# Projection-stage startup waits split by producer, and ScalarE table sets preloaded in the projection and convolution stages

A Trainium2 kernel in raw Bass, reviewed for correctness before it was run.

## The reference

~~~python
import math
import jax, jax.numpy as jnp
from jax import lax
import numpy as np
D_MODEL = 1024
BATCH = 1
SEQ = 2048
DEPTH = 1
N_META = 16
MLA_HEADS = 4
QK_NOPE_DIM = 128
QK_ROPE_DIM = 64
QK_HEAD_DIM = QK_NOPE_DIM + QK_ROPE_DIM
V_HEAD_DIM = 128
Q_LORA_RANK = 256
KV_LORA_RANK = 256
ROPE_THETA = 10000.0
Q_BLOCK = 128
DN_HEADS = 4
DN_HEAD_DIM = 128
DN_WIDTH = DN_HEADS * DN_HEAD_DIM
DN_CONV_WIDTH = 4
DN_CHUNK = 64
MIX_WIDTH = MLA_HEADS * V_HEAD_DIM + DN_WIDTH
IN_COLS = Q_LORA_RANK + KV_LORA_RANK + QK_ROPE_DIM + 3 * DN_WIDTH + DN_WIDTH + 2 * DN_HEADS
D_FF = 2816
FFN_CONV_WIDTH = 3
NORM_EPS = 1e-6
kernel_name = "hymba_mla_gdn_convglu_layer"
def _rmsnorm(x, w):
    xf = x.astype(jnp.float32)
    y = xf * lax.rsqrt(jnp.mean(xf * xf, axis=-1, keepdims=True) + NORM_EPS)
    return (y * w.astype(jnp.float32)).astype(x.dtype)
def _l2norm(x):
    return x * lax.rsqrt(jnp.sum(x * x, axis=-1, keepdims=True) + NORM_EPS)
def _causal_dwconv(x, w):
    width, channels = w.shape
    return lax.conv_general_dilated(
        x, w[:, None, :].astype(x.dtype), window_strides=(1,),
        padding=[(width - 1, 0)], dimension_numbers=("NWC", "WIO", "NWC"),
        feature_group_count=channels)
def _rope(x, pos):
    half = x.shape[-1] // 2
    inv_freq = ROPE_THETA ** (-jnp.arange(half, dtype=jnp.float32) / half)
    ang = pos.astype(jnp.float32)[:, None] * inv_freq[None, :]
    cos = jnp.cos(ang)[None, :, None, :]
    sin = jnp.sin(ang)[None, :, None, :]
    xf = x.astype(jnp.float32)
    x1, x2 = xf[..., :half], xf[..., half:]
    return jnp.concatenate([x1 * cos - x2 * sin, x1 * sin + x2 * cos], axis=-1).astype(x.dtype)
def _causal_attention(q, k, v):
    B, H, L, dq = q.shape
    dv = v.shape[-1]
    nb = -(-L // Q_BLOCK)
    Lp = nb * Q_BLOCK
    pad = ((0, 0), (0, 0), (0, Lp - L), (0, 0))
    q, k, v = jnp.pad(q, pad), jnp.pad(k, pad), jnp.pad(v, pad)
    scale = 1.0 / math.sqrt(dq)
    q_blocks = q.reshape(B, H, nb, Q_BLOCK, dq).transpose(2, 0, 1, 3, 4)
    key_pos = jnp.arange(Lp)
    def one_block(args):
        qb, start = args
        s = jnp.einsum("bhqd,bhkd->bhqk", qb, k).astype(jnp.float32) * scale
        q_pos = start + jnp.arange(Q_BLOCK)
        mask = key_pos[None, :] <= q_pos[:, None]
        p = jax.nn.softmax(jnp.where(mask, s, -jnp.inf), axis=-1)
        return jnp.einsum("bhqk,bhkd->bhqd", p.astype(v.dtype), v)
    out = lax.map(one_block, (q_blocks, jnp.arange(nb) * Q_BLOCK))
    return out.transpose(1, 2, 0, 3, 4).reshape(B, H, Lp, dv)[:, :, :L]
def _mla(q_lat, kv_lat, k_pe, pos, q_a_norm_w, w_q_b, kv_a_norm_w, w_kv_b,
         q_norm_w, k_norm_w, mla_out_norm_w):
    B, L, _ = q_lat.shape
    q = (_rmsnorm(q_lat, q_a_norm_w) @ w_q_b).reshape(B, L, MLA_HEADS, QK_HEAD_DIM)
    kv = (_rmsnorm(kv_lat, kv_a_norm_w) @ w_kv_b).reshape(B, L, MLA_HEADS, QK_NOPE_DIM + V_HEAD_DIM)
    k_nope, v = kv[..., :QK_NOPE_DIM], kv[..., QK_NOPE_DIM:]
    k = jnp.concatenate(
        [k_nope, jnp.broadcast_to(k_pe[:, :, None, :], (B, L, MLA_HEADS, QK_ROPE_DIM))], axis=-1)
    q = _rmsnorm(q, q_norm_w)
    k = _rmsnorm(k, k_norm_w)
    q = jnp.concatenate([q[..., :QK_NOPE_DIM], _rope(q[..., QK_NOPE_DIM:], pos)], axis=-1)
    k = jnp.concatenate([k[..., :QK_NOPE_DIM], _rope(k[..., QK_NOPE_DIM:], pos)], axis=-1)
    o = _causal_attention(q.transpose(0, 2, 1, 3), k.transpose(0, 2, 1, 3), v.transpose(0, 2, 1, 3))
    o = _rmsnorm(o.transpose(0, 2, 1, 3), mla_out_norm_w)
    return o.reshape(B, L, MLA_HEADS * V_HEAD_DIM)
def _chunk_gated_delta_rule(q, k, v, g, beta):
    B, H, T, dk = q.shape
    dv = v.shape[-1]
    C = DN_CHUNK
    N = T // C
    q = q * (1.0 / math.sqrt(dk))
    q = q.reshape(B, H, N, C, dk)
    k = k.reshape(B, H, N, C, dk)
    v = v.reshape(B, H, N, C, dv)
    g = jnp.cumsum(g.reshape(B, H, N, C), axis=-1)
    beta = beta.reshape(B, H, N, C)
    tri = jnp.tril(jnp.ones((C, C), dtype=bool))
    strict = jnp.tril(jnp.ones((C, C), dtype=jnp.float32), -1)
    decay = jnp.exp(jnp.where(tri, g[..., :, None] - g[..., None, :], -jnp.inf))
    k_beta = k * beta[..., None]
    v_beta = v * beta[..., None]
    a_strict = jnp.einsum("bhnid,bhnjd->bhnij", k_beta, k) * decay * strict
    eye = jnp.eye(C, dtype=jnp.float32)
    t_inv = lax.linalg.triangular_solve(
        eye + a_strict, jnp.broadcast_to(eye, a_strict.shape),
        left_side=True, lower=True, unit_diagonal=True)
    u = jnp.einsum("bhnij,bhnjd->bhnid", t_inv, v_beta)
    w = jnp.einsum("bhnij,bhnjd->bhnid", t_inv, k_beta * jnp.exp(g)[..., None])
    qk = jnp.einsum("bhnid,bhnjd->bhnij", q, k) * decay
    def step(S, inp):
        q_c, k_c, u_c, w_c, g_c, qk_c = inp
        v_new = u_c - jnp.einsum("bhcd,bhde->bhce", w_c, S)
        o = (jnp.einsum("bhcd,bhde->bhce", q_c * jnp.exp(g_c)[..., None], S)
             + jnp.einsum("bhij,bhje->bhie", qk_c, v_new))
        g_last = g_c[..., -1]
        S = (S * jnp.exp(g_last)[..., None, None]
             + jnp.einsum("bhcd,bhce->bhde", k_c * jnp.exp(g_last[..., None] - g_c)[..., None], v_new))
        return S, o
    to_scan = lambda t: jnp.moveaxis(t, 2, 0)
    S0 = jnp.zeros((B, H, dk, dv), jnp.float32)
    _, o = lax.scan(step, S0, (to_scan(q), to_scan(k), to_scan(u), to_scan(w), to_scan(g), to_scan(qk)))
    return jnp.moveaxis(o, 0, 2).reshape(B, H, T, dv)
def _gated_deltanet(qkv, z, a, b, dn_conv_w, dn_A_log, dn_dt_bias, dn_out_norm_w):
    B, L, _ = qkv.shape
    qkv = jax.nn.silu(_causal_dwconv(qkv, dn_conv_w)).astype(jnp.float32)
    heads = lambda t: t.reshape(B, L, DN_HEADS, DN_HEAD_DIM).transpose(0, 2, 1, 3)
    q = _l2norm(heads(qkv[..., :DN_WIDTH]))
    k = _l2norm(heads(qkv[..., DN_WIDTH:2 * DN_WIDTH]))
    v = heads(qkv[..., 2 * DN_WIDTH:])
    beta = jax.nn.sigmoid(b.astype(jnp.float32)).transpose(0, 2, 1)
    g = (-jnp.exp(dn_A_log.astype(jnp.float32))
         * jax.nn.softplus(a.astype(jnp.float32) + dn_dt_bias.astype(jnp.float32))).transpose(0, 2, 1)
    pad = (-N_META) % DN_CHUNK
    p4 = ((0, 0), (0, 0), (pad, 0), (0, 0))
    p3 = ((0, 0), (0, 0), (pad, 0))
    o = _chunk_gated_delta_rule(jnp.pad(q, p4), jnp.pad(k, p4), jnp.pad(v, p4),
                                jnp.pad(g, p3), jnp.pad(beta, p3))[:, :, pad:]
    o = _rmsnorm(o.transpose(0, 2, 1, 3), dn_out_norm_w)
    o = o * jax.nn.silu(z.reshape(B, L, DN_HEADS, DN_HEAD_DIM).astype(jnp.float32))
    return o.reshape(B, L, DN_WIDTH).astype(qkv.dtype if False else z.dtype)
def _conv_glu(h, w_gate, w_up, ffn_conv_w, ffn_conv_b, w_down):
    gate = _causal_dwconv(h @ w_gate, ffn_conv_w) + ffn_conv_b
    return (jax.nn.silu(gate) * (h @ w_up)) @ w_down
def setup_inputs(seed: int = 0) -> dict:
    key = jax.random.key(seed)
    ks = jax.random.split(key, 26)
    f32 = jnp.float32
    nrm = lambda k, shape, scale: jax.random.normal(k, shape, f32) * scale
    gain = lambda k, shape: 1.0 + 0.02 * jax.random.normal(k, shape, f32)
    Ld = DEPTH
    dt = jnp.exp(jax.random.uniform(ks[14], (Ld, DN_HEADS), f32, math.log(1e-3), math.log(1e-1)))
    return {
        "x": nrm(ks[0], (BATCH, SEQ, D_MODEL), 1.0),
        "meta_tokens": nrm(ks[1], (N_META, D_MODEL), 1.0),
        "attn_norm_w": gain(ks[2], (Ld, D_MODEL)),
        "w_in": nrm(ks[3], (Ld, D_MODEL, IN_COLS), D_MODEL ** -0.5),
        "q_a_norm_w": gain(ks[4], (Ld, Q_LORA_RANK)),
        "w_q_b": nrm(ks[5], (Ld, Q_LORA_RANK, MLA_HEADS * QK_HEAD_DIM), Q_LORA_RANK ** -0.5),
        "kv_a_norm_w": gain(ks[6], (Ld, KV_LORA_RANK)),
        "w_kv_b": nrm(ks[7], (Ld, KV_LORA_RANK, MLA_HEADS * (QK_NOPE_DIM + V_HEAD_DIM)), KV_LORA_RANK ** -0.5),
        "q_norm_w": gain(ks[8], (Ld, QK_HEAD_DIM)),
        "k_norm_w": gain(ks[9], (Ld, QK_HEAD_DIM)),
        "mla_out_norm_w": gain(ks[10], (Ld, V_HEAD_DIM)),
        "dn_conv_w": nrm(ks[11], (Ld, DN_CONV_WIDTH, 3 * DN_WIDTH), DN_CONV_WIDTH ** -0.5),
        "dn_A_log": jnp.log(jax.random.uniform(ks[12], (Ld, DN_HEADS), f32, 1.0, 16.0)),
        "dn_dt_bias": dt + jnp.log(-jnp.expm1(-dt)),
        "dn_out_norm_w": gain(ks[13], (Ld, DN_HEAD_DIM)),
        "w_out": nrm(ks[15], (Ld, MIX_WIDTH, D_MODEL), MIX_WIDTH ** -0.5),
        "ffn_norm_w": gain(ks[16], (Ld, D_MODEL)),
        "w_gate": nrm(ks[17], (Ld, D_MODEL, D_FF), D_MODEL ** -0.5),
        "w_up": nrm(ks[18], (Ld, D_MODEL, D_FF), D_MODEL ** -0.5),
        "ffn_conv_w": nrm(ks[19], (Ld, FFN_CONV_WIDTH, D_FF), FFN_CONV_WIDTH ** -0.5),
        "ffn_conv_b": nrm(ks[20], (Ld, D_FF), 0.01),
        "w_down": nrm(ks[21], (Ld, D_FF, D_MODEL), D_FF ** -0.5),
    }
def reference(x, meta_tokens, attn_norm_w, w_in, q_a_norm_w, w_q_b, kv_a_norm_w, w_kv_b,
              q_norm_w, k_norm_w, mla_out_norm_w, dn_conv_w, dn_A_log, dn_dt_bias,
              dn_out_norm_w, w_out, ffn_norm_w, w_gate, w_up, ffn_conv_w, ffn_conv_b, w_down):
    B = x.shape[0]
    meta = jnp.broadcast_to(meta_tokens[None].astype(x.dtype), (B, N_META, D_MODEL))
    h = jnp.concatenate([meta, x], axis=1)
    L = h.shape[1]
    pos = jnp.arange(L, dtype=jnp.int32)
    c1 = Q_LORA_RANK
    c2 = c1 + KV_LORA_RANK
    c3 = c2 + QK_ROPE_DIM
    c4 = c3 + 3 * DN_WIDTH
    c5 = c4 + DN_WIDTH
    c6 = c5 + DN_HEADS
    for l in range(DEPTH):
        u = _rmsnorm(h, attn_norm_w[l])
        proj = u @ w_in[l]
        q_lat, kv_lat, k_pe = proj[..., :c1], proj[..., c1:c2], proj[..., c2:c3]
        dn_qkv, dn_z = proj[..., c3:c4], proj[..., c4:c5]
        dn_a, dn_b = proj[..., c5:c6], proj[..., c6:]
        y_mla = _mla(q_lat, kv_lat, k_pe, pos, q_a_norm_w[l], w_q_b[l], kv_a_norm_w[l], w_kv_b[l],
                     q_norm_w[l], k_norm_w[l], mla_out_norm_w[l])
        y_dn = _gated_deltanet(dn_qkv, dn_z, dn_a, dn_b, dn_conv_w[l], dn_A_log[l], dn_dt_bias[l],
                               dn_out_norm_w[l])
        mixed = jnp.concatenate([y_mla, y_dn], axis=-1)
        h = h + mixed @ w_out[l]
        h = h + _conv_glu(_rmsnorm(h, ffn_norm_w[l]), w_gate[l], w_up[l], ffn_conv_w[l],
                          ffn_conv_b[l], w_down[l])
    return h[:, N_META:]
_drawn_inputs = setup_inputs
def setup_inputs(seed=0):
    import zlib
    import numpy as np
    out = dict(_drawn_inputs(seed))
    spreads = {}
    factors = {'q_a_norm_w': 4.972,
     'kv_a_norm_w': 2.909,
     'q_norm_w': 4.541,
     'k_norm_w': 4.69,
     'mla_out_norm_w': 11.256,
     'dn_out_norm_w': 21.721,
     'ffn_norm_w': 4.694,
     'ffn_conv_b': 27.318}
    for name, (base, spread) in spreads.items():
        noise = np.random.default_rng([zlib.crc32(name.encode()), seed]).standard_normal(out[name].shape)
        drawn = base * np.exp(spread * noise) if base else spread * noise
        out[name] = __import__('jax').numpy.asarray(drawn.astype(out[name].dtype))
    for name, factor in factors.items():
        out[name] = (out[name] * factor).astype(out[name].dtype)
    return out
~~~

## The kernel before

This version passed the check below.

Parts that the change does not touch are left out, as marked.

~~~python
import collections
from contextlib import ExitStack
import numpy as np
import concourse.bass as bass
from concourse import mybir
F32 = mybir.dt.float32
F32R = mybir.dt.float32r
ALU = mybir.AluOpType
ACT = mybir.ActivationFunctionType
AX = mybir.AxisListType
P = 128
SEQ = 2048
N_META = 16
L = N_META + SEQ
TILES = -(-L // P)
LP = TILES * P
D = 1024
KD = D // P
HEADS = 4
NOPE, ROPE, VD = 128, 64, 128
QK = NOPE + ROPE
HALF = ROPE // 2
LORA = 256
DNW = 512
CHUNK = 64
DN_PAD = (-N_META) % CHUNK
CHUNKS = (DN_PAD + L) // CHUNK
C_KPE = 2 * LORA
C_QKV = C_KPE + ROPE
C_Z = C_QKV + 3 * DNW
C_AB = C_Z + DNW
TOKW = 2 * LORA + DNW + ROPE + 2 * HEADS
D_FF = 2816
FT = D_FF // P
EPS = 1e-6
OUT_EARLY, OUT_SPLIT = 4, 3
OUT_STEPS = ("eps_set", "z_exp", "z_one", "squared", "summed", "log", "rooted", "gated", "yg_ready", "mixed", "turned", "m_half",
             "m_ready")
QW, KVW = HEADS * QK, HEADS * (NOPE + VD)
# ... lines 40 to 78 left out
class Room:
    def __init__(self, nc, ctx, stage, side="left"):
        self.nc, self.ctx, self.stage, self.side, self.made = nc, ctx, stage, side, []
    def sb(self, name, shape, dt=F32):
        return self.ctx.enter_context(self.nc.sbuf_tensor(f"{self.stage}_{name}", shape, dt, side=self.side))
    def ps(self, name, shape, dt=F32):
        return self.ctx.enter_context(self.nc.psum_tensor(f"{self.stage}_{name}", shape, dt))
    def sem(self, name):
        self.made.append(self.nc.alloc_semaphore(f"{self.stage}_{name}"))
# ... lines 88 to 100 left out
def stage_project(nc, A, S):
    with ExitStack() as ctx:
        r = Room(nc, ctx, "pj")
        PIECE = 368
        COLUMNS = ((0, 0, PIECE), (1, PIECE, PIECE), (2, 2 * PIECE, TOKW - 2 * PIECE))
        w_hi = r.sb("w_hi", [P, KD, TOKW], F32R)
        w_lo = r.sb("w_lo", [P, KD, TOKW], F32R)
        w_raw = [r.sb(f"w_raw{i}", [P, TOKW]) for i in range(KD)]
        gain = r.sb("gain", [P, D])
        ident = S["ident"]
        eps = r.sb("eps", [P, 1])
        xt = [r.sb(f"xt{i}", [P, D]) for i in range(2)]
        xn = [r.sb(f"xn{i}", [P, D]) for i in range(2)]
        u_hi = [r.sb(f"u_hi{i}", [P, KD, P], F32R) for i in range(2)]
        u_lo = [r.sb(f"u_lo{i}", [P, KD, P], F32R) for i in range(2)]
        tok = [r.sb(f"tok{i}", [P, TOKW]) for i in range(2)]
        junk = r.sb("junk", [P, D])
        ss = [r.sb(f"ss{i}", [P, 4]) for i in range(2)]
        wd = [r.sb(f"wd{i}", [P, 2, 2, 512]) for i in range(2)]
        td = r.sb("td", [P, 4, 512])
        l_hi, l_lo, lat = S["q_l_hi"][:, :, :], S["q_l_lo"][:, :, :], S["q_lat"][0]
        lat_st, first = r.sb("lat_st", [P, 6]), S["q_first"]
        LAT_TILE = TILES - 4
        pT = r.ps("pT", [P, KD, P])
        pP = [r.ps(f"pP{i}", [P, 3, 512]) for i in range(2)]
        w_loaded, w_half, w_ready = r.sems("w_loaded", KD), r.sem("w_half"), r.sem("w_ready")
        consts, id_made, head_loaded = r.sem("consts"), S["id_made"], r.sem("head_loaded")
        x_loaded, x_sum, x_root, x_inv = r.sems("x_loaded"), r.sems("x_sum"), r.sems("x_root"), r.sems("x_inv")
        xn_ready, turned, hi_ready, u_ready = r.sems("xn_ready"), r.sems("turned"), r.sems("hi_ready"), r.sem("u_ready")
        projected, tok_ready = r.sems("projected"), r.sems("tok_ready")
        u_stored, tok_stored = r.sems("u_stored"), r.sems("tok_stored")
        wd_loaded, combined, td_stored = r.sems("wd_loaded"), r.sem("combined"), r.sem("td_stored")
        block = ctx.enter_context(nc.Block())
        @block.sync
        def _(sp):
            def load(t, s, u):
                if t >= 2:
                    sp.wait_ge(xn_ready[s], u)
                if t == 0:
                    sp.dma_start(xt[0][0:N_META, :], A["meta_tokens"]).then_inc(head_loaded, 16)
                    sp.dma_start(xt[0][N_META:P, :], A["x"][0, 0:P - N_META, :]).then_inc(x_loaded[0], 16)
                elif t == TILES - 1:
                    sp.dma_start(xt[s][0:L % P, :], A["x"][0, SEQ - L % P:SEQ, :]).then_inc(x_loaded[s], 16)
                else:
                    sp.dma_start(xt[s][:, :], A["x"][0, t * P - N_META:t * P - N_META + P, :]).then_inc(x_loaded[s], 16)
            load(0, 0, 0)
            sp.dma_start(gain[:, :], A["attn_norm_w"][0:1, :].to_broadcast([P, D])).then_inc(consts, 16)
            load(1, 1, 0)
            for k in range(KD):
                w = A["w_in"][0, k * P:k * P + P, :]
                for to, of, n in ((0, 0, 2 * LORA), (2 * LORA, C_Z, DNW), (2 * LORA + DNW, C_KPE, ROPE),
                                  (2 * LORA + DNW + ROPE, C_AB, 2 * HEADS)):
                    sp.dma_start(w_raw[k][:, to:to + n], w[:, of:of + n]).then_inc(w_loaded[k], 16)
            def store(t, s, u):
                cols = slice(t * P, t * P + P)
                sp.wait_ge(u_ready, t + 1)
                sp.dma_start(S["uT"][0, :, :, cols], f(u_hi[s][:, :, :])).then_inc(u_stored[s], 16)
                sp.dma_start(S["uT"][1, :, :, cols], f(u_lo[s][:, :, :])).then_inc(u_stored[s], 16)
            def store_tok(t, s, u):
                sp.wait_ge(tok_ready[s], u + 1)
                sp.dma_start(S["tok"][t * P:t * P + P, :], tok[s][:, :]).then_inc(tok_stored[s], 16)
            def load_latents(t, s, u):
                if t == 3:
                    for i, to in enumerate(S["q_lat"]):
                        sp.wait_ge(tok_stored[i], 16)
                        sp.dma_start(to[:, :], S["tok"][i * P:i * P + P, 0:2 * LORA]).then_inc(S["q_lat_loaded"][i], 16)
            plain(TILES, (2, lambda t, s, u: load(t, s, u) if t >= 2 else None), (0, store), (-1, store_tok), (0, load_latents))
            for s in range(2):
# ... lines 169 to 171 left out
        def _(pool):
            make_identity(pool, ident, id_made)
            def load(j):
                if j >= 2:
# ... lines 176 to 194 left out
                b11, b12, b21, b22 = w[:, 0, 0, :], w[:, 0, 1, :], w[:, 1, 0, :], w[:, 1, 1, :]
                pool.wait_ge(wd_loaded[j % 2], 16 * (j // 2 + 1))
                if j:
                    pool.wait_ge(td_stored, 16 * j)
                pool.tensor_tensor(to[:, 0, :], b12, b11, ALU.subtract).then_inc(combined, 1)
                pool.tensor_tensor(to[:, 2, :], b22, b12, ALU.subtract).then_inc(combined, 1)
                pool.wait_ge(combined, 4 * j + 1)
                pool.tensor_tensor(to[:, 1, :], b22, to[:, 0, :], ALU.subtract).then_inc(combined, 1)
                pool.wait_ge(combined, 4 * j + 3)
                pool.tensor_tensor(to[:, 3, :], b21, to[:, 1, :], ALU.subtract).then_inc(combined, 1)
                pool.wait_ge(combined, 4 * j + 4)
                pool.dma_start(S["td"][:, j, :, :].rearrange("m p n -> p m n"), to[:, :, :]).then_inc(td_stored, 16)
                if j == 2:
                    load_next()
                if j + 2 < PAIRS:
                    done = 1 + 3 * j // 2
                    pool.wait_ge(projected[done % 2], done // 2 + 1)
                    load(j + 2)
            pool.wait_ge(td_stored, 16 * PAIRS)
        @block.scalar
        def _(act):
            def split(k):
                act.wait_ge(w_loaded[k], 64)
                act.activation(w_hi[:, k, :], w_raw[k][:, :], ACT.Copy).then_inc(w_half, 1)
            def front(t):
                s, u = t % 2, t // 2
                if t == 0:
                    act.wait_ge(head_loaded, 16)
                    act.wait_ge(consts, 17)
                act.wait_ge(x_loaded[s], 16 * (u + 1))
                act.activation(junk[:, :], xt[s][:, :], ACT.Square, accum_out=ss[s][:, 0:1]).then_inc(x_sum[s], 1)
                act.wait_ge(x_sum[s], u + 1)
                act.activation(ss[s][:, 1:2], ss[s][:, 0:1], ACT.Sqrt, bias=eps[:, :],
                               scale=1.0 / D).then_inc(x_root[s], 1)
            def mid(t):
                s, u = t % 2, t // 2
                act.wait_ge(turned[s], u + 1)
                if u:
                    act.wait_ge(u_stored[s], 32 * u)
                act.activation(u_hi[s][:, :, :], pT[:, :, :], ACT.Copy).then_inc(hi_ready[s], 1)
            def back(t):
                s, u = t % 2, t // 2
                act.wait_ge(projected[s], u + 1)
                if u:
                    act.wait_ge(tok_stored[s], 16 * u)
                act.activation(tok[s][:, 0:2 * PIECE].rearrange("p (b n) -> p b n", b=2), pP[s][:, 0:2, 0:PIECE], ACT.Copy)
                act.activation(tok[s][:, 2 * PIECE:TOKW], pP[s][:, 2, 0:TOKW - 2 * PIECE], ACT.Copy).then_inc(tok_ready[s], 1)
            def latents():
                act.wait_ge(S["q_lat_loaded"][0], 16)
                for n in range(2):
# ... lines 245 to 247 left out
                act.wait_ge(first["lat_sum"], 1)
                act.activation(lat_st[:, 2:4], lat_st[:, 0:2], ACT.Sqrt, bias=eps[:, :], scale=1.0 / LORA).then_inc(first["lat_root"], 1)
            def latents_hi():
                act.wait_ge(first["lat_turned"], 1)
# ... lines 252 to 257 left out
            split(2)
            mid(1)
            for k in range(3, KD):
                split(k)
            front(2)
            front(3)
            mid(2)
            back(0)
            back(1)
            for t in range(3, TILES):
                if t + 1 < TILES:
                    front(t + 1)
                mid(t)
                back(t - 1)
                if t == LAT_TILE - 3:
                    latents()
                if t == LAT_TILE:
                    latents_hi()
            back(TILES - 1)
        @block.vector
        def _(dve):
            dve.memset(eps[:, :], EPS).then_inc(consts, 1)
            dve.wait_ge(consts, 17)
            def front(t):
                s, u = t % 2, t // 2
                dve.wait_ge(x_root[s], u + 1)
                dve.reciprocal(ss[s][:, 2:3], ss[s][:, 1:2]).then_inc(x_inv[s], 1)
                dve.wait_ge(x_inv[s], u + 1)
                if u:
                    dve.wait_ge(turned[s], u)
                dve.scalar_tensor_tensor(out=xn[s][:, :], in0=xt[s][:, :], scalar=ss[s][:, 2:3], in1=gain[:, :],
                                         op0=ALU.mult, op1=ALU.mult).then_inc(xn_ready[s], 1)
            def mid(t):
                s, u = t % 2, t // 2
                dve.wait_ge(hi_ready[s], u + 1)
                if u:
                    dve.wait_ge(projected[s], u)
                dve.tensor_tensor(u_lo[s][:, :, :], pT[:, :, :], f(u_hi[s][:, :, :]), ALU.subtract).then_inc(u_ready, 1)
            def split(k):
                dve.wait_ge(w_half, k + 1)
                dve.tensor_tensor(w_lo[:, k, :], w_raw[k][:, :], f(w_hi[:, k, :]), ALU.subtract).then_inc(w_ready, 1)
            def latents():
                dve.wait_ge(S["q_consts"], 96)
                dve.wait_ge(first["lat_root"], 1)
                dve.reciprocal(lat_st[:, 4:6], lat_st[:, 2:4]).then_inc(first["lat_inv"], 1)
                dve.wait_ge(first["lat_inv"], 1)
                for n in range(2):
                    part = slice(n * LORA, (n + 1) * LORA)
                    m = dve.scalar_tensor_tensor(out=lat[:, part], in0=lat[:, part], scalar=lat_st[:, 4 + n:5 + n],
                                                 in1=S["q_lat_gain"][:, part], op0=ALU.mult, op1=ALU.mult)
# ... lines 308 to 330 left out
        def _(pe):
            pe.wait_ge(id_made, 2)
            def turn(t):
                pe.wait_ge(xn_ready[t % 2], t // 2 + 1)
# ... lines 335 to 382 left out
def stage_qkv(nc, A, S):
    with ExitStack() as ctx:
        r = Room(nc, ctx, "qkv")
        KPE_RING = 6
# ... lines 387 to 389 left out
        ident = S["ident"]
        eps = r.sb("eps", [P, 1])
        lat = [r.sb(f"lat{i}", [P, 2 * LORA]) for i in range(2)]
        kpe = [r.sb(f"kpe{i}", [P, ROPE]) for i in range(KPE_RING)]
# ... lines 394 to 421 left out
        pX = r.ps("pX", [P, 3, 4, P])
        eps_set, id_made, w_half, w_ready = r.sem("eps_set"), S["id_made"], r.sem("w_half"), r.sem("w_ready")
        kg_ready = r.sem("kg_ready")
        lat_loaded, kpe_loaded = S["q_lat_loaded"], r.sems("kpe_loaded", KPE_RING)
# ... lines 426 to 435 left out
        W_PARTS = (slice(0, QW), slice(QW, QW + KVW))
# ... lines 437 to 508 left out
        def _(act):
# ... lines 510 to 519 left out
            def latents(t, s, u):
# ... lines 521 to 531 left out
                act.wait_ge(lat_first, t)
                act.activation(st[s][:, 2:4], st[s][:, 0:2], ACT.Sqrt, bias=eps[:, :],
                               scale=1.0 / LORA).then_inc(lat_root[s], 1)
                if t == 1:
# ... lines 536 to 562 left out
            def roots(t, s, u):
                act.wait_ge(sums_all[s], u + 1)
                act.activation(hs[s][:, 1, :], hs[s][:, 0, :], ACT.Sqrt, bias=eps[:, :],
                               scale=1.0 / QK).then_inc(roots_made[s], 1)
            def out(t, s, u):
# ... lines 568 to 574 left out
            act.wait_ge(S["q_consts"], 96)
            act.wait_ge(eps_set, 1)
            plain(TILES, (0, heads), (2, latents_hi), (0, squares), (-2, out), (0, roots), (4, latents))
        @block.vector
        def _(dve):
# ... lines 580 to 634 left out
            def out_rope(t, s, u):
                dve.wait_ge(qx_ready[s], u + 1)
                dve.tensor_copy(kx[s][:, 4:6, :], pX[:, 2, 2:4, :]).then_inc(kx_ready[s], 1)
            dve.memset(eps[:, :], EPS).then_inc(eps_set, 1)
            weights(0)
            dve.wait_ge(S["q_consts"], 96)
            plain(TILES, (2, latents_lo), (-2, out_nope), (0, heads), (-2, out_rope), (1, rotary_key), (0, scale), (4, latents))
        @block.tensor
        def _(pe):
            pe.wait_ge(id_made, 2)
            def latents(t, s, u):
                pe.wait_ge(latn_ready[s], u + 1)
# ... lines 647 to 689 left out
def gates(nc, ctx, A, S, bank, ident, id_made):
    r = Room(nc, ctx, "gt")
    W = NC * 2
# ... lines 693 to 816 left out
    def products(pe):
        pe.wait_ge(chain_v, 8)
        pe.wait_ge(id_made, 2)
        gf = g[:, :, :].rearrange("p c g -> p (c g)")
        pe.matmul(pA[:, 0:W], tri, gf, start=True, stop=True)
# ... lines 822 to 830 left out
def delta_masks(r, pool, S):
# ... lines 832 to 848 left out
    def square_mask(i, b):
# ... lines 850 to 853 left out
        keep(b[:, :], [[w, P // w], [0, w]], w - 1, -1, ALU.is_ge, 0.0)
    step(pool.memset(S["dn_eps"][:, :], EPS))
    step(pool.memset(S["dn_q_log"][:, :], Q_LOG))
    step(pool.memset(S["dn_ones"][:, :], 1.0))
# ... lines 858 to 870 left out
def stage_conv(nc, A, S):
    with ExitStack() as ctx:
        r = Room(nc, ctx, "cv")
        MT, TAPS = CV_MT, CV_TAPS
        NG, CG = 2, 3
        N = L // (NG * CG)
        YW = DT * P
        TURNED = 2 * DNW // P
# ... lines 879 to 888 left out
        pT = [r.ps(f"pT{i}", [P, 4, P]) for i in range(2)]
        consts, id_made, taps_turned, zeroed = S["cv_consts"], S["id_made"], r.sem("taps_turned"), r.sem("zeroed")
        taps_ready, hi_loaded, lo_loaded = r.sem("taps_ready"), S["cv_hi_loaded"], r.sems("lo_loaded", NG)
        w_loaded, w_half, w_ready = S["cv_w_loaded"], r.sems("w_half"), r.sems("w_ready")
# ... lines 893 to 896 left out
        (gates_load, gates_cleared, gates_masks, gates_decays, gates_sums, gates_ends, gates_vectors, gates_products, gates_turn,
         gates_finished, gates_bank_free) = gates(nc, ctx, A, S, pT[1][:, :, :].rearrange("p q n -> p (q n)"), ident, id_made)
        QUADS = [(q, list(b)) for q, b in enumerate(np.array_split(np.arange(DT), -(-DT // 4)))]
        NQ = len(QUADS)
        ACT_QUADS, DVE_QUADS = (NQ + 1) // 2, NQ // 2
# ... lines 902 to 904 left out
        LAST_PLACE = 2 * HEADS - 1
# ... lines 906 to 943 left out
                    sp.wait_ge(active[s], u + (NG if t == MT - 1 else 1))
                    sp.dma_start(S["yT"][(column(t) + HEADS) % (2 * HEADS)], y[s][:, :]).then_inc(y_stored[s], 16)
            def store_turned(t, s, u):
                if t < TURNED:
                    sp.wait_ge(out_act, ACT_QUADS * (t + 1))
                    sp.dma_start(S["dtok"][:, t * P:t * P + P].rearrange("(j p) d -> p j d", p=P), ob[:, :, :]).then_inc(stored, 16)
            plain(MT, (1, load), (-1, store), (-2, store_turned))
            sp.wait_ge(y_stored[0], y_stores_of(MT))
        @block.gpsimd
        def _(pool):
            gates_cleared(pool)
            gates_load(pool)
            gates_masks(pool)
            pool.memset(raw[:, 0:TAPS - 1], 0.0).then_inc(zeroed, 1)
            for s in range(2):
                pool.memset(y[s][:, 0:DN_PAD], 0.0).then_inc(zeroed, 1)
                pool.memset(y[s][:, DN_PAD + L:YW], 0.0).then_inc(zeroed, 1)
            clear_spent(nc, S)
            delta_masks(r, pool, S)
        @block.scalar
        def _(act):
            def split(t, s, u):
                act.wait_ge(w_loaded[s], 16 * (u + 1))
                act.wait_ge(product[s], NG * u)
                act.activation(w_hi[s][:, :, :], w_raw[s][:, :, :], ACT.Copy).then_inc(w_half[s], 1)
            def out(g):
                def run(t, s, u):
                    act.wait_ge(product[s], NG * u + g + 1)
                    if t:
                        act.wait_ge(convolved[1 - s], u + s)
                    o = TAPS - 1 + g * CG * N
                    act.activation(raw[:, o:o + CG * N].rearrange("p (c n) -> p c n", c=CG),
                                   pG[g][:, :, 0:N], ACT.Copy).then_inc(raw_out[g], 1)
                return run
            def silu(t, s, u):
                if t == MT - 1:
                    for g in range(NG):
                        act.wait_ge(last_part[g], 1)
                        part = y[s][:, DN_PAD + g * CG * N:DN_PAD + (g + 1) * CG * N]
                        act.activation(part, part, ACT.Silu).then_inc(active[s], 1)
                        if g == 0:
                            act.wait_ge(active[s], u + 1)
                            act.activation(S["dn_kqT0"][:, LAST_PLACE, :], y[s][:, 0:P], ACT.Copy)
# ... lines 987 to 1068 left out
        def _(pe):
            pe.wait_ge(id_made, 2)
            pe.wait_ge(consts, 16)
            pe.transpose(pT[0][:, 0, 0:TAPS * MT], taps_in[:, :], ident[0:TAPS * MT, 0:TAPS * MT]).then_inc(taps_turned, 1)
            PASSES = ((w_hi, u_hi), (w_lo, u_hi), (w_hi, u_lo))
            FIRST_ORDER = {(0, 2): (1, 0), (1, 0): (1, 1), (1, 1): (0, 2)}
# ... lines 1075 to 1123 left out
AT_QB = 4
AT_GW = AT_QB * P
AT_GROUPS = SEQ // AT_GW
AT_ORDER = [(h, g) for h in range(HEADS) for g in range(AT_GROUPS)]
def at_key_part(g):
    return slice(N_META + AT_GW * g if g else 0, N_META + AT_GW * (g + 1))
CV_MT, CV_TAPS = 3 * DNW // P, 4
def cv_column(t):
    return (t + DNW // P) % CV_MT
BIG = 1e30
LEVELS = 6
DT = -(-CHUNKS // 2)
UNITS = 4
NC = 2 * DT
GLB, NGC, ED, BETA = range(4)
KINDS = 4
C2 = P // 2
HALVES = (slice(0, C2), slice(C2, P))
Q_LOG = -0.5 * float(np.log(P))
def stage_delta(nc, A, S):
    with ExitStack() as ctx:
        r = Room(nc, ctx, "dn")
        UH = UNITS * C2
        STEPS = LEVELS - 1
        LOADS = 3
        level_of, ident, off, eps, q_log, ones = (S[f"dn_{x}"] for x in ("level", "ident", "off", "eps", "q_log", "ones"))
        sc, egl = S["sc"], S["egl"]
        kqT = [S["dn_kqT0"]] + [r.sb(f"kqT{i}", [P, 2 * HEADS, P]) for i in range(1, LOADS)]
# ... lines 1152 to 1318 left out
        def _(act):
            act.preload_act_table_set("natural_log_exp_and_others")
            def square(t, s, u):
                act.wait_ge(loaded[t % LOADS], 128 * (t // LOADS + 1))
# ... lines 1323 to 1326 left out
            def inverse(t, s, u):
                act.wait_ge(sums[s], u + 1)
                act.wait_ge(late_ready[s], u)
                act.activation(lg[s][:, :], ss[s][:, :], ACT.Ln, bias=eps[:, :]).then_inc(logs[s], 1)
                act.wait_ge(logs[s], u + 1)
                act.activation(rr[s][:, :], lg[s][:, :], ACT.Exp, scale=-0.5).then_inc(roots[s], 1)
# ... lines 1333 to 1559 left out
def stage_attention(nc, A, S):
    with ExitStack() as ctx:
        r = Room(nc, ctx, "at")
        QB, GW, GROUPS, ORDER, key_part = AT_QB, AT_GW, AT_GROUPS, AT_ORDER, at_key_part
        NG = len(ORDER)
        STEPS = [QB * (g + 1) + 1 for _, g in ORDER]
        SCALE = float(QK) ** -0.5
        NPS, NPT, NPX = 3, 3, 3
        WIDEST = [max(N_META + P * (QB * g + i + 1) for _, g in ORDER[x::2] for i in range(QB)) for x in range(2)]
# ... lines 1569 to 1578 left out
        PIECES = [[x for i in range(QB * g, QB * g + QB) for x in cut(i)] for g in range(GROUPS)]
        PB = [sum(len(PIECES[g]) for _, g in ORDER[:n]) for n in range(NG + 1)]
        SB = [sum(STEPS[:n]) for n in range(NG + 1)]
        SLACK = [3] + [4] * (GROUPS - 1)
# ... lines 1583 to 1598 left out
        TURN = {x: i for i, x in enumerate([(0, 0)] + [x for n in range(NG) for m in range(STEPS[n]) for x in turns(n, m)]
                                           + [(NG - 1, None)])}
        SPLITS = [("k", 0), ("kr", 0), ("k", 1), ("kr", 1), ("v", 0), ("k", 2), ("kr", 2), ("v", 1),
                  ("k", 3), ("kr", 3), ("v", 2), ("v", 3)]
        NS = len(SPLITS)
        EARLY = 5
        SPLIT_AT = {}
# ... lines 1606 to 1641 left out
        ez, yg, mix = (ez0, ez1), S["wo_raw"][:, 0, :], S["wo_raw"][:, 1, :]
        out_st, eps = r.sb("out_st", [P, 3, 2 * HEADS]), r.sb("eps", [P, 1])
        step = S["wo_step"]
        LAST_HEAD = GROUPS * (HEADS - 1)
        pS = [r.ps(f"pS{i}", [P, 512]) for i in range(NPS)]
        pT = [r.ps(f"pT{i}", [P, QB, P]) for i in range(NPT)]
        pO = [r.ps(f"pO{i}", [P, GW]) for i in range(2)]
        id_made, mask_made, m_loaded = S["id_made"], r.sem("mask_made"), S["at_m_loaded"]
        vm_clear = r.sem("vm_clear")
        vm_half, vm_ready, meta_pe, meta_dve, meta_act = (r.sem(x) for x in ("vm_half", "vm_ready", "meta_pe", "meta_dve", "meta_act"))
# ... lines 1652 to 1706 left out
        def _(pool):
# ... lines 1708 to 1712 left out
            def first_gate():
                pool.wait_ge(S["wo_gains"], 32)
                pool.wait_ge(S["wo_y_loaded"][0], 32)
                pool.wait_ge(S["wo_w_ready"], OUT_SPLIT)
                for half, gain in ((1, 1), (0, 0)):
                    part = slice(half * DNW, (half + 1) * DNW)
                    pool.tensor_tensor(yg[:, part].rearrange("p (h d) -> p h d", d=P),
                                       first_y[:, part].rearrange("p (h d) -> p h d", d=P),
                                       S["wo_gain"][:, gain:gain + 1, :].to_broadcast([P, HEADS, P]), ALU.mult).then_inc(step["gated"], 1)
                pool.wait_ge(S["wo_z_inv"][0], 1)
                pool.tensor_tensor(zg, first_z[0], ez[0], ALU.mult).then_inc(step["gated"], 1)
# ... lines 1724 to 1750 left out
        def _(act):
            act.preload_act_table_set("natural_log_exp_and_others")
            act.wait_ge(id_made, 2)
            def split_q(n):
                s = n % 2
# ... lines 1756 to 1811 left out
            def first_roots():
                act.wait_ge(step["eps_set"], 1)
                act.wait_ge(step["summed"], 1)
                act.activation(out_st[:, 1, :], out_st[:, 0, :], ACT.Ln, bias=eps[:, :], scale=1.0 / P).then_inc(step["log"], 1)
                act.wait_ge(step["log"], 1)
                act.activation(out_st[:, 2, :], out_st[:, 1, :], ACT.Exp, scale=-0.5).then_inc(step["rooted"], 1)
# ... lines 1818 to 1822 left out
            FIRST = {(13, 8): lambda: first_weights(0), (14, 2): lambda: first_weights(1), (14, 3): lambda: first_weights(2),
# ... lines 1824 to 1862 left out
        def _(dve):
# ... lines 1864 to 1946 left out
            FIRST = {(13, 8): lambda: first_weights(0), (14, 2): lambda: first_weights(1), (14, 3): lambda: first_weights(2),
                     (14, 5): lambda: first_gate(0), (14, 7): first_sums, (14, 11): first_scale, (15, 2): lambda: first_gate(1),
                     (15, 6): first_lo}
            dve.memset(eps[:, :], EPS).then_inc(step["eps_set"], 1)
            split_q(0)
            for x in range(2):
# ... lines 1953 to 1996 left out
        def _(pe):
            pe.wait_ge(id_made, 2)
            def scores(n, k):
                h, g = ORDER[n]
# ... lines 2001 to 2097 left out
def stage_out(nc, A, S):
    with ExitStack() as ctx:
        r = Room(nc, ctx, "ot")
        NH = 2 * HEADS
        REST = L - (TILES - 1) * P
# ... lines 2103 to 2106 left out
        T_RING = 3
        t_more = r.sb("t_more", [P, 4, 512])
        t_out = [w_raws[:, 2 * i:2 * i + 2, :].rearrange("p a (b n) -> p (a b) n", b=2) for i in range(2)] + [t_more[:, :, :]]
        gain = S["wo_gain"]
        ffn_gain = r.sb("ffn_gain", [P, D])
        ident = S["ident"]
        eps = r.sb("eps", [P, 1])
        y = [r.sb("y0", [P, NH, P]), S["wo_y1"]]
        z = [r.sb(f"z{i}", [P, DNW]) for i in range(2)]
# ... lines 2116 to 2126 left out
        U_RING = 6
        u = [r.sb(f"u{i}", [P, KD, P]) for i in range(U_RING)]
        U_SPARE = 2
        AT_START = OUT_EARLY + 2
        w_raw = [w_raws[:, i % OUT_EARLY, :] for i in range(AT_START)] + [
            u[U_SPARE + i][:, :, :].rearrange("p k n -> p (k n)") for i in range(KD - AT_START)]
        JOINED = [x for half in (0, 1024) for x in range(half // P, (half + 512 + N_META - 1) // P + 1)]
# ... lines 2134 to 2136 left out
        w_loaded, w_half, w_ready = S["wo_loaded"], S["wo_w_half"], S["wo_w_ready"]
        consts, id_made, eps_set, head_loaded = r.sem("consts"), S["id_made"], r.sem("eps_set"), r.sem("head_loaded")
        y_loaded, z_loaded, res_loaded = S["wo_y_loaded"], S["wo_z_loaded"], r.sems("res_loaded")
        squared, z_exp, summed, logs, rooted = (r.sems(x) for x in ("squared", "z_exp", "summed", "logs", "rooted"))
# ... lines 2141 to 2147 left out
        LAST_GROUP = (N_META + AT_GW * (AT_GROUPS - 1)) // P
# ... lines 2149 to 2181 left out
        def _(pool):
            pool.wait_ge(S["wo_gains"], 32)
            def gate(t, s, u):
# ... lines 2185 to 2187 left out
                pool.tensor_tensor(yg[s][:, HEADS:, :], y[s][:, HEADS:, :],
                                   gain[:, 1:2, :].to_broadcast([P, HEADS, P]), ALU.mult).then_inc(gated, 1)
                pool.tensor_tensor(yg[s][:, 0:HEADS, :], y[s][:, 0:HEADS, :],
                                   gain[:, 0:1, :].to_broadcast([P, HEADS, P]), ALU.mult)
                pool.wait_ge(z_inv[s], u + 1)
                if t >= 2:
# ... lines 2194 to 2211 left out
            gate(1, 1, 0)
            pool.dma_start(res[0][0:N_META, :], A["meta_tokens"]).then_inc(head_loaded, 16)
            pool.dma_start(res[0][N_META:P, :], A["x"][0, 0:P - N_META, :]).then_inc(res_loaded[0], 16)
            pool.dma_start(res[1][:, :], A["x"][0, P - N_META:2 * P - N_META, :]).then_inc(res_loaded[1], 16)
# ... lines 2216 to 2220 left out
        def _(act):
            act.wait_ge(eps_set, 1)
            def weights(*rows):
                for k in rows:
# ... lines 2225 to 2236 left out
            def roots(t, s, u):
                act.wait_ge(summed[s], seen(s, u + 1))
                act.activation(st[s][:, 1, :], st[s][:, 0, :], ACT.Ln, bias=eps[:, :], scale=1.0 / P).then_inc(logs[s], 1)
                if t >= 3:
                    act.wait_ge(mixed[s], seen(s, u))
# ... lines 2242 to 2261 left out
            def norm2(t, s, u):
# ... lines 2263 to 2265 left out
                act.wait_ge(h2_sum[s], u + 1)
                act.activation(st2[s][:, 1:2], st2[s][:, 0:1], ACT.Ln, bias=eps[:, :], scale=1.0 / D).then_inc(h2_log[s], 1)
                act.wait_ge(h2_log[s], u + 1)
                act.activation(st2[s][:, 2:3], st2[s][:, 1:2], ACT.Exp, scale=-0.5).then_inc(h2_root[s], 1)
# ... lines 2270 to 2273 left out
            opened(2, 0, 1)
            act.dma_start(ffn_gain[:, :], A["ffn_norm_w"][0:1, :].to_broadcast([P, D])).then_inc(consts, 16)
            weights(6, 7)
            hi(1, 1, 0)
# ... lines 2278 to 2283 left out
        def _(dve):
            dve.memset(eps[:, :], EPS).then_inc(eps_set, 1)
            def weights(*rows):
                for k in rows:
# ... lines 2288 to 2328 left out
            def norm2(t, s, u):
                dve.wait_ge(multiplied[s], u + 1)
                if isinstance(t, int) and t == 0:
                    dve.wait_ge(head_loaded, 16)
                dve.wait_ge(res_loaded[s], 16 * (u + 1))
                dve.wait_ge(h2_stored[s], 16 * u)
                dve.tensor_tensor(h2[s][:, :], pP[s][:, :, :].rearrange("p b n -> p (b n)"), res[s][:, :],
                                  ALU.add).then_inc(h2_ready[s], 1)
            def normed(t, s, u):
                if t == 0:
                    dve.wait_ge(consts, 16)
                dve.wait_ge(h2_root[s], u + 1)
                dve.wait_ge(xn_turned[s], u)
# ... lines 2342 to 2354 left out
        def _(pe):
            pe.wait_ge(id_made, 2)
            def turn(t, s, u):
                pe.wait_ge(mixed[s], seen(s, u + 1))
# ... lines 2359 to 2389 left out
PAIRS = FT // 2
UNITS_7 = 7
STRASSEN = (("M1", "A11", "B11"), ("M6", "S2", "T2"), ("M2", "A12", "B21"), ("M5", "S1", "T1"), ("M7", "S3", "T3"),
            ("M4", "A22", "T4"), ("M3", "S4", "B22"))
GS_ORDER = ("S1", "S2", "S3", "S4", "A11", "A12", "A22")
TD_ORDER = (0, 2, 1, 3)
Down = collections.namedtuple("Down", "loads first_a scalar split_a first_b vector tensor second_split second_count")
def down_parts(nc, ctx, A, S, pM, mem, after, U, bank_out):
    r = Room(nc, ctx, "fd")
    N = 512
    TILE_PAIRS = 8
    BANKS = 8
    A_RING, RAW_RING, Y_RING = 3, 8, 5
# ... lines 2403 to 2411 left out
    GROUPS = ((0, 2), (1, 4), (3, 6), (5,))
# ... lines 2413 to 2420 left out
    E = len(work)
    B_ORDER = [i for group in GROUPS for i in group]
    NB = len(B_ORDER)
    B_LAST = [at[(i, TILE_PAIRS - 1)] for i in B_ORDER]
    B_AT = {0: (1,), **{B_LAST[b - 2] + 1: (b,) for b in range(2, NB)}}
    OUT_CORNER = {2: (0, 0), 3: (1, 1), 6: (0, 1), 5: (1, 0)}
# ... lines 2427 to 2598 left out
def stage_gate_up(nc, A, S):
    with ExitStack() as ctx:
        r = Room(nc, ctx, "fu")
        B = 512
        HALVES_K = KD // 2
        TAPS = 3
        HALO = TAPS - 1
        SETS = 2 * PAIRS
        PHASES = 2 * SETS
        RING = 6
        AHEAD = RING - 1
        BANKS = 8
        POOL_SPLITS = (5, 6)
        FIRST_SPLITS = UNITS_7 - len(POOL_SPLITS)
# ... lines 2613 to 2621 left out
        GROUPS = 4
        GW = P // GROUPS
# ... lines 2624 to 2632 left out
        pM = [r.ps(f"pM{i}", [P, B]) for i in range(BANKS)]
        consts, taps_turned, taps_ready = (r.sem(x) for x in ("consts", "taps_turned", "taps_ready"))
        id_made = S["id_made"]
        head_zero, head_loaded, pick_made = (r.sem(x) for x in ("head_zero", "head_loaded", "pick_made"))
        u_loaded, u_half, u_ready = r.sems("u_loaded", UNITS_7), r.sem("u_half"), r.sem("u_ready")
        raw_loaded, combined, w_half, w_ready = r.sems("raw_loaded"), r.sem("combined"), r.sem("w_half"), r.sem("w_ready")
# ... lines 2639 to 2648 left out
        ROW_A, ROW_B = slice(0, P), slice(P, 2 * P)
# ... lines 2650 to 2666 left out
        G_CORNERS = ((0, 0, "A11"), (1, 0, "A12"), (1, 1, "A22"))
        U = UNITS_7 * PHASES
        LAST = U - UNITS_7
# ... lines 2670 to 2672 left out
        A_SIZE = PAIRS * P
# ... lines 2674 to 2755 left out
        def _(pool):
            pool.dma_start(taps_in[0:TAPS * FT, :], A["ffn_conv_w"][0].rearrange("j (m p) -> (j m) p", p=P)).then_inc(consts, 16)
            pool.dma_start(taps_in[TAPS * FT:, :], A["ffn_conv_b"][0].rearrange("(m p) -> m p", p=P)).then_inc(consts, 16)
            pool.memset(head[:, :, :], 0.0).then_inc(head_zero, 1)
            pool.wait_ge(head_zero, 1)
            pool.dma_start(head[:, :, 0:HALO], S["u2T"][:, :, N_META - HALO:N_META]).then_inc(head_loaded, 16)
            def weights(n, m):
                ph = 2 * n + m
# ... lines 2764 to 2907 left out
        def _(dve):
            def taps_out():
                dve.wait_ge(taps_turned, 1)
                dve.tensor_copy(taps[:, :], pM[BANKS - 1][:, 0:(TAPS + 1) * FT]).then_inc(taps_ready, 1)
                dve.wait_ge(id_made, 2)
                dve.tensor_reduce(pick[:, :], ident[:, :].rearrange("p (j t) -> p t j", t=GW)[:, 0:HALO, :], AX.X,
                                  ALU.add).then_inc(pick_made, 1)
# ... lines 2915 to 3035 left out
        def _(pe):
            pe.wait_ge(id_made, 2)
            def turn_taps():
                n_taps = (TAPS + 1) * FT
                pe.wait_ge(consts, 32)
                pe.transpose(pM[BANKS - 1][:, 0:n_taps], taps_in[:, :], ident[0:n_taps, 0:n_taps]).then_inc(taps_turned, 1)
            def bank_free(q):
# ... lines 3043 to 3064 left out
            def halo_products(n):
                if n == 0:
                    pe.wait_ge(taps_ready, 1)
                    pe.wait_ge(head_loaded, 16)
                else:
                    pe.wait_ge(t12_out, n)
# ... lines 3071 to 3093 left out
def build(nc, A, S):
# ... lines 3095 to 3103 left out
    with (nc.cleanup_on_exit(), ExitStack() as whole, ExitStack() as project_to_qkv, ExitStack() as qkv_to_conv, ExitStack() as conv_to_delta,
          ExitStack() as delta_to_attention, ExitStack() as attention_to_out, ExitStack() as delta_to_out):
        r = Room(nc, whole, "id")
        S["ident"], S["id_made"] = r.sb("ident", [P, P]), r.sem("made")
        r = of_project = Room(nc, project_to_qkv, "qw")
        S["qw_raw"], S["q_lat_gain"] = r.sb("raw", [P, 2, QW + KVW]), r.sb("lat_gain", [P, 2 * LORA])
# ... lines 3110 to 3157 left out
SCRATCH = {
# ... lines 3159 to 3164 left out
_INS = ["x", "meta_tokens", "attn_norm_w", "w_in", "q_a_norm_w", "w_q_b", "kv_a_norm_w", "w_kv_b", "q_norm_w",
# ... lines 3166 to 3171 left out
def declare(nc, arrays):
    A = {name: nc.dram_tensor(f"in_{name}", arrays[f"in_{name}"].shape, F32, kind="ExternalInput").ap()
         for name in _INS + ["rope"]}
    A["out"] = nc.dram_tensor("out", (1, SEQ, D), F32, kind="ExternalOutput").ap()
    S = {name: nc.dram_tensor(f"scr_{name}", shape, F32, kind="Internal").ap() for name, shape in SCRATCH.items()}
# ... lines 3177 to 3187 left out
~~~

## The change

The projection stage used one semaphore, `consts`, for both the gain broadcast DMA and the epsilon memset, so ScalarE and VectorE sat idle until the gain landed. The change gives each producer its own semaphore. ScalarE's first sum and root now wait only for epsilon, and VectorE waits for the gain just before the first multiply that reads it. ScalarE also preloads the sqrt table set at the start of projection and the combined log/exp set at the start of convolution, so the table loads run while the engine would be waiting for data anyway.

~~~diff
--- before.py
+++ after.py
@@ -123,9 +123,9 @@
         LAT_TILE = TILES - 4
         pT = r.ps("pT", [P, KD, P])
         pP = [r.ps(f"pP{i}", [P, 3, 512]) for i in range(2)]
         w_loaded, w_half, w_ready = r.sems("w_loaded", KD), r.sem("w_half"), r.sem("w_ready")
-        consts, id_made, head_loaded = r.sem("consts"), S["id_made"], r.sem("head_loaded")
+        gain_loaded, eps_set, id_made, head_loaded = r.sem("gain_loaded"), r.sem("eps_set"), S["id_made"], r.sem("head_loaded")
         x_loaded, x_sum, x_root, x_inv = r.sems("x_loaded"), r.sems("x_sum"), r.sems("x_root"), r.sems("x_inv")
         xn_ready, turned, hi_ready, u_ready = r.sems("xn_ready"), r.sems("turned"), r.sems("hi_ready"), r.sem("u_ready")
         projected, tok_ready = r.sems("projected"), r.sems("tok_ready")
         u_stored, tok_stored = r.sems("u_stored"), r.sems("tok_stored")
@@ -143,9 +143,9 @@
                     sp.dma_start(xt[s][0:L % P, :], A["x"][0, SEQ - L % P:SEQ, :]).then_inc(x_loaded[s], 16)
                 else:
                     sp.dma_start(xt[s][:, :], A["x"][0, t * P - N_META:t * P - N_META + P, :]).then_inc(x_loaded[s], 16)
             load(0, 0, 0)
-            sp.dma_start(gain[:, :], A["attn_norm_w"][0:1, :].to_broadcast([P, D])).then_inc(consts, 16)
+            sp.dma_start(gain[:, :], A["attn_norm_w"][0:1, :].to_broadcast([P, D])).then_inc(gain_loaded, 16)
             load(1, 1, 0)
             for k in range(KD):
                 w = A["w_in"][0, k * P:k * P + P, :]
                 for to, of, n in ((0, 0, 2 * LORA), (2 * LORA, C_Z, DNW), (2 * LORA + DNW, C_KPE, ROPE),
@@ -212,16 +212,17 @@
                     load(j + 2)
             pool.wait_ge(td_stored, 16 * PAIRS)
         @block.scalar
         def _(act):
+            act.preload_act_table_set("sqrt_and_others")
             def split(k):
                 act.wait_ge(w_loaded[k], 64)
                 act.activation(w_hi[:, k, :], w_raw[k][:, :], ACT.Copy).then_inc(w_half, 1)
             def front(t):
                 s, u = t % 2, t // 2
                 if t == 0:
                     act.wait_ge(head_loaded, 16)
-                    act.wait_ge(consts, 17)
+                    act.wait_ge(eps_set, 1)
                 act.wait_ge(x_loaded[s], 16 * (u + 1))
                 act.activation(junk[:, :], xt[s][:, :], ACT.Square, accum_out=ss[s][:, 0:1]).then_inc(x_sum[s], 1)
                 act.wait_ge(x_sum[s], u + 1)
                 act.activation(ss[s][:, 1:2], ss[s][:, 0:1], ACT.Sqrt, bias=eps[:, :],
@@ -275,15 +276,16 @@
                     latents_hi()
             back(TILES - 1)
         @block.vector
         def _(dve):
-            dve.memset(eps[:, :], EPS).then_inc(consts, 1)
-            dve.wait_ge(consts, 17)
+            dve.memset(eps[:, :], EPS).then_inc(eps_set, 1)
             def front(t):
                 s, u = t % 2, t // 2
                 dve.wait_ge(x_root[s], u + 1)
                 dve.reciprocal(ss[s][:, 2:3], ss[s][:, 1:2]).then_inc(x_inv[s], 1)
                 dve.wait_ge(x_inv[s], u + 1)
+                if t == 0:
+                    dve.wait_ge(gain_loaded, 16)
                 if u:
                     dve.wait_ge(turned[s], u)
                 dve.scalar_tensor_tensor(out=xn[s][:, :], in0=xt[s][:, :], scalar=ss[s][:, 2:3], in1=gain[:, :],
                                          op0=ALU.mult, op1=ALU.mult).then_inc(xn_ready[s], 1)
@@ -961,8 +963,9 @@
             clear_spent(nc, S)
             delta_masks(r, pool, S)
         @block.scalar
         def _(act):
+            act.preload_act_table_set("natural_log_exp_and_others")
             def split(t, s, u):
                 act.wait_ge(w_loaded[s], 16 * (u + 1))
                 act.wait_ge(product[s], NG * u)
                 act.activation(w_hi[s][:, :, :], w_raw[s][:, :, :], ACT.Copy).then_inc(w_half[s], 1)
~~~

## The check

The check is the build for the chip, then a run in the instruction-level simulator with its race detector on. The run must end, and the outputs must be finite and agree with the reference within bounds. The ways it can end:

A. it passes
B. a data race: two accesses to the same memory (SBUF, PSUM or DRAM) that nothing orders, a PSUM bank conflict among them
C. a semaphore race: a wait that different increments can meet, or an increment or clear that is not ordered with a wait and can change what the wait sees
D. deadlock or hang: instructions wait on each other for ever, whether the build finds the cycle, the simulator stops, or the run times out
E. NaN or inf turns up in an output or on the way
F. wrong values: finite, but they differ from the reference by more than the check allows
G. a read of memory that was never written or still holds another tile's data, or an access out of bounds
H. the build refuses the kernel: no space, an operand or instruction that the hardware rules do not allow, or a check of the builder such as low-precision accumulation
I. the chip stops the program with an error

## The review, before the run

**`gain` (SBUF).** The only writer is the sync-queue broadcast DMA, now `.then_inc(gain_loaded, 16)`. The only reader shown is VectorE's `scalar_tensor_tensor(... in1=gain[:, :] ...)` in `front`. The new `if t == 0: dve.wait_ge(gain_loaded, 16)` sits ahead of that read. Every later `front(t)` follows it in the same VectorE stream, so one wait covers all tiles. The total is 16 against a wait of 16, from one DMA. The Trainium skill's DMA page says only the full 16 means all data has landed, and this wait uses the full value.

**`eps` (SBUF).** VectorE's memset writes it and increments `eps_set` by 1. ScalarE reads it as the bias of `ACT.Sqrt` in `front` and again in `latents`. `front(0)` waits `eps_set` at 1 before its root, and both `front` and `latents` run on ScalarE after that. VectorE never reads `eps`, so dropping its own `dve.wait_ge(consts, 17)` loses nothing there.

**What the old wait on 17 may have ordered by accident.**
- ScalarE read no gain. Its input `xt[0]` comes from two DMAs, and `head_loaded` at 16 and `x_loaded[0]` at 16 are both still waited.
- VectorE reads `xt[0]` after `x_root[0]`, which ScalarE increments after those two waits and after `x_sum`. The order is therefore transitive.
- `split` on VectorE waits `w_half`, `mid` waits `hi_ready`, and `latents` waits `q_consts` and `lat_root`. None of them needs the gain.
- Reuse of `xt[s]` still hangs on `xn_ready[s]`, which is incremented by the multiply that reads both `xt` and `gain`.

**Semaphore races.** The old semaphore mixed 16 from a DMA with 1 from VectorE. The new ones have one producer and one increment each, so no wait can be met by a different increment. Both are consumed inside the block: VectorE consumes `gain_loaded` and ScalarE consumes `eps_set`. Both increments are therefore settled before the stage ends and before the later `clear_spent(nc, S)`. `Room.sem` makes it with `nc.alloc_semaphore`, like the stage's other semaphores, so the extra semaphore should join the same bookkeeping.

**Deadlock.** The sync queue issues `load(0)`, the gain DMA and `load(1)` with no waits, since the `t >= 2` guard skips `xn_ready`. VectorE reaches the gain wait after `x_inv[0]`, and nothing upstream of that DMA depends on VectorE. The memset is VectorE's first instruction, so ScalarE's `eps_set` wait is always satisfied.

**Build.** The unpack has four names and four values. `pj_eps_set` and `pj_gain_loaded` do not clash with `qkv_eps_set` or `ot_eps_set`. No remaining use of `consts` in `stage_project` appears in the lines shown. The stage holds one more semaphore, 40 against 39 by the shown declarations. The total up to the clear is not visible, so the limit on semaphores is a small open risk.

**Table sets.** The Trainium skill's ScalarE page lists both set names and says cheap functions such as copy come in every set. Projection's visible functions are Copy, Square and Sqrt, which suit `sqrt_and_others`. `natural_log_exp_and_others` is already preloaded in the delta and attention stages.

Convolution is different, because it also runs `ACT.Silu`, which that set is not documented to contain. Correctness then rests on the usual load being inserted before an activation whose function is missing from the active set. That insertion was already needed before this change, and a preload only sets the starting state. No operand, scale or bias changes.

**Least trusted place.** The preload in `stage_conv`, where one block mixes the preloaded set with Silu, unlike the earlier preloaded stages as far as they are shown. The semaphore total comes next.

Chances: A 89%, B 2%, C 1.5%, D 1%, E 0.5%, F 1.5%, G 0.5%, H 3.5%, I 0.5%.

Forecast: A

## The result

The version passed the check. It also gave the right result on a Trainium2 chip.

## Why

**The gain.** The sync queue's broadcast DMA writes `gain` and ends in `.then_inc(gain_loaded, 16)`. The reader shown is VectorE's `scalar_tensor_tensor` in `front`, with `in1=gain[:, :]`. The new lines `if t == 0:` and `dve.wait_ge(gain_loaded, 16)` stand before that instruction in the same stream.

`gain` is not written again in the code shown. One wait in the first trip therefore covers every later tile, provided `front(0)` is the first `front` that VectorE executes. The VectorE call sequence is left out, so this order is not seen directly. Omitting the wait would have let the multiply read `gain` before the DMA landed. A wait on a value below 16 would have been unsound too, because the Trainium skill's page on DMA says only the full 16 means all data has landed.

**Epsilon.** VectorE's first instruction is `dve.memset(eps[:, :], EPS).then_inc(eps_set, 1)`. ScalarE waits `act.wait_ge(eps_set, 1)` at `t == 0`, ahead of the `ACT.Sqrt` that takes `bias=eps[:, :]`. Another reader, `latents`, is called at `t == LAT_TILE - 3`. With 17 tiles that is `t == 10` in the ScalarE loop, after the first wait; the call of `front(0)` is in the lines left out ahead of that loop. Dropping this wait would have left a cross-engine write and read with nothing between them.

**What the wait on 17 covered before.** The old `consts` reached 17 as 16 from the DMA plus 1 from the memset. Both engines waited for both events. Of the two, in the lines shown, ScalarE uses only epsilon. VectorE uses only the gain and wrote epsilon itself.

The other input of the multiply, `xt[0]`, keeps its own order. ScalarE waits `head_loaded` at 16 and `x_loaded[0]` at 16, squares the tile, then increments `x_sum` and `x_root`. VectorE waits `x_root` and its own `x_inv` before it reads `xt[0]`. The release of `xt[s]` to the sync queue is still `xn_ready[s]`, incremented by the multiply.

**Progress.** In sync code order, `load(0, 0, 0)`, the gain DMA and `load(1, 1, 0)` come first. None has a wait in front of it, since `load` waits `xn_ready` only for `t >= 2`. VectorE's wait on the gain therefore depends on no work of VectorE. The memset has nothing in front of it, so ScalarE's wait on epsilon is met. Had the gain DMA been placed after the sync queue's first wait on `xn_ready`, VectorE would have waited for a DMA that itself waited for VectorE.

**Semaphore identity.** Each new semaphore has one increment shown and one wait shown, so the wait can be met only by its own producer.

**Table sets.** The preloads change no operand, scale or bias. Projection's shown functions are Copy, Square and Sqrt. Convolution also runs `ACT.Silu`, which the skill's ScalarE page does not list for `natural_log_exp_and_others`. That page says a load is normally inserted before every activation that needs one. On that account the preload only sets the starting state. The correct result on the chip agrees with this but does not show where the loads were placed.

**Not settled.** The table loads in the built program, the total semaphore count and any gain in time are not shown. No run with a wait removed is shown, so the failures described for those slips are not run.

## On a chip

The Trainium skill's ScalarE page says that a function missing from the active table set gives a wrong result without a fault, and nothing shown says whether the simulator models table sets. A simulator pass alone would therefore leave the mix of a preloaded set and `ACT.Silu` open; the correct run on the chip closes it for that run.

## The review in hindsight

The forecast was right. The deciding step was to split the old wait on 17 by what each engine reads: epsilon on ScalarE, gain on VectorE. The review then followed `xt[0]` through `x_root` to show that nothing else had leaned on the old wait. The progress argument was also sound, because the gain DMA has no wait ahead of it on the sync queue.

One step claimed more than was checked: "Projection's visible functions are Copy, Square and Sqrt, which suit `sqrt_and_others`". The skill page names Copy among the fillers and Sqrt as that set's anchor, but does not list Square there. The argument used for Silu, that a load is inserted where one is needed, covers Square as well and should have carried both.

The review also said that one wait covers all tiles because every later `front(t)` follows. That holds if `front(0)` comes first in the VectorE stream, which it took as given although the VectorE calls are left out.

## What to carry to other kernels

When one semaphore that joins two producers is split, list for each engine what it reads or overwrites after the old wait, and check that each item still has a wait or a chain of waits behind it. A wait guarded by the first trip covers later trips only if that trip runs first in the same engine's stream and the buffer is not rewritten. Wait for the full 16 of a DMA, and check that the DMA does not stand behind a wait for work that the engine waiting for it does only after that wait. For a table preload, compare the set with every function the block runs, since the ScalarE page says a function missing from the active set gives wrong values silently, and check that a load is inserted for any function the set lacks.
